# A change to a kernel

A Trainium2 kernel in Tile. Each change is traced through the code before it is run; then its result is given, and at the end why.

## The inputs

From the reference program:

~~~python
D_MODEL = 2048
BATCH = 1
SEQ = 256
DEPTH = 1
GRID_W = 64
CTX_LEN = 256
EPS = 1e-6
MLA_HEADS = 8
MLA_NOPE = 128
MLA_ROPE = 64
MLA_V = 128
MLA_Q_RANK = 512
MLA_KV_RANK = 512
MLA_SCALE = (MLA_NOPE + MLA_ROPE) ** -0.5
ROPE_BASE = 10000.0
NA_HEADS = 4
NA_HEAD_DIM = 128
NA_KH = 8
NA_KW = 16
NA_SCALE = NA_HEAD_DIM ** -0.5
FN_GROUPS = 4
FN_CH = 128
MLA_WIDTH = MLA_HEADS * MLA_V
NA_WIDTH = NA_HEADS * NA_HEAD_DIM
FN_WIDTH = FN_GROUPS * FN_CH
MIX_WIDTH = MLA_WIDTH + NA_WIDTH + FN_WIDTH
IN_SPLITS = (MLA_Q_RANK, MLA_KV_RANK, MLA_ROPE, NA_WIDTH, NA_WIDTH, NA_WIDTH, FN_WIDTH)
IN_COLS = sum(IN_SPLITS)
D_FF = 5632
CONV_W = 3
Q_BLOCK = 128
HEAD_DIM = 64
A_Q_HEADS = 16
A_KV_HEADS = 4
A_GROUP = A_Q_HEADS // A_KV_HEADS
WINDOW = 128
B_HEADS = 16
BLOCK = 128
D_FF_2 = ((8 * D_MODEL // 3 + 255) // 256) * 256
A_Q_W = A_Q_HEADS * HEAD_DIM
A_KV_W = A_KV_HEADS * HEAD_DIM
B_W = B_HEADS * HEAD_DIM
IN_WIDTH = sum(IN_SPLITS_2)
_drawn_inputs = setup_inputs
def setup_inputs(seed=0):
    out = dict(first_inputs(seed))
    for name, value in second_inputs(seed + 1).items():
        if name != "x":
            out[name + "_2"] = value
    return out
def setup_inputs(seed=0):
    import zlib
    import numpy as np
    out = dict(_drawn_inputs(seed))
    spreads = {}
    factors = {'g_attn': 7.577,
     'g_ffn': 3.292,
     'g_q': 8.0,
     'g_kv': 8.0,
     'na_rpb': 8.0,
     'conv_b': 4.058,
     'norm_mix_g_2': 5.144,
     'sink_logits_2': 17.777,
     'norm_ffn_g_2': 4.065,
     'norm_final_g_2': 7.653}
    for name, (base, spread) in spreads.items():
        noise = np.random.default_rng([zlib.crc32(name.encode()), seed]).standard_normal(out[name].shape)
        drawn = base * np.exp(spread * noise) if base else spread * noise
        out[name] = __import__('jax').numpy.asarray(drawn.astype(out[name].dtype))
    for name, factor in factors.items():
        out[name] = (out[name] * factor).astype(out[name].dtype)
    return out
~~~

## The kernel

This version passes the check below. Parts that the changes do not touch are left out, as marked.

~~~python
import numpy as np
import concourse.bass as bass
import concourse.tile as tile
from concourse import mybir
F32 = mybir.dt.float32
F32R = mybir.dt.float32r
AF = mybir.ActivationFunctionType
ALU = mybir.AluOpType
AX = mybir.AxisListType
PSUM = bass.MemoryType.PSUM
P = 128
T = 256
D = 2048
KD = D // P
# ... lines 15 to 26 left out
C_D3, C_M01, C_MNEG, C_TRI, C_NEG1 = 2242, 2626, 2754, 2882, 3010
C_END = 3138
V_B = 0
V_GATTN, V_GFFN, V_GFIN, V_NMIX, V_NFFN, V_NFIN = 96, 112, 128, 144, 160, 176
V_GQ, V_GKV = 192, 196
# ... lines 32 to 54 stand in the diff
            self.u_dma < self.nraw or self.free[self.u_dma - self.nraw]
        ):
            tag, ap, n, cuts = self.units[self.u_dma]
            t = self.rawp.tile([P, 2048], F32, tag="raw", name=f"raw{self.u_dma}")
# ... lines 59 to 142 stand in the diff
    def d1(q):
        for ct in range(16):
# ... lines 145 to 150 stand in the diff
            f1(i)
    for tag, n in (("qa", 8), ("ka", 2), ("va", 2), ("qb", 8), ("kb", 8), ("vb", 8), ("ga", 16)):
        for i in range(n):
            add(tag, a["w" + tag][i], H2)
    for i in range(16):
        add("gb", a["wgb"][i], H2)
        add("ya", a["wya"][i], H2)
# ... lines 158 to 172 left out
def emit(tc, nc, a, dump=lambda name, t: None):
    V, S, PE = nc.vector, nc.scalar, nc.tensor
    open_pools = []
    def pool(name, bufs=1, side="left", space=None):
        kw = dict(name=name, bufs=bufs, reuse_waits="tile")
        if space is not None:
            kw["space"] = space
        else:
            kw["side"] = side
        cm = tc.tile_pool(**kw)
        p = cm.__enter__()
        open_pools.append(cm)
        p_cm[id(p)] = cm
        return p
    p_cm = {}
    def close(p):
        cm = p_cm.pop(id(p))
        open_pools.remove(cm)
        cm.__exit__(None, None, None)
    def mm(out, l, r, start, stop, **kw):
        PE.matmul(out, l, r, start=start, stop=stop, **kw)
    def mm3(out, wh, wl, xh, xl, first, last, **kw):
        PE.matmul(out, wh, xh, start=first, stop=False, **kw)
        PE.matmul(out, wh, xl, start=False, stop=False, **kw)
        PE.matmul(out, wl, xh, start=False, stop=last, **kw)
    cpool = pool("const")
# ... lines 199 to 205 stand in the diff
            try:
                next(bgq[0])
                n -= 1
            except StopIteration:
                bgq.pop(0)
# ... lines 211 to 223 stand in the diff
    nc.gpsimd.dma_start(cst, a["cst"][:, 0:C_PERS])
    ident = cst[:, C_ID:C_ID + 128]
    ones = cst[:, C_ONE:C_ONE + 128]
    sel = cst[:, C_SEL:C_SEL + 2]
    vec = cpool.tile([P, V_END], F32, name="vec")
    nc.gpsimd.dma_start(vec, a["vec"])
    sinks = cpool.tile([P, 16], F32, name="sinks")
    nc.gpsimd.dma_start(sinks, a["sinks"].partition_broadcast(P))
    modc = cpool.tile([P, 64], F32, name="modc")
    small = pool("small", 4)
    keep = pool("keep")
    K8 = keep.tile([P, 8, T], F32R, name="K8")
    def rsqrt_tok(acc, ntt, psp, pstag, name):
        pm = psp.tile([P, 512], F32, tag=pstag, name=f"pm_{name}")
        for t in range(ntt):
            mm(pm[:, t:t + 1], acc[:, t * P:(t + 1) * P], ones[:, 0:1], True, True)
        return pm
    def rsqrt_of(src, n, inv_dim, y):
        m = small.tile([P, 4], F32, tag="rs_m", name="rs_m")
        s = small.tile([P, 4], F32, tag="rs_s", name="rs_s")
        t = small.tile([P, 4], F32, tag="rs_t", name="rs_t")
        m, s, t = m[:, :n], s[:, :n], t[:, :n]
        V.tensor_scalar(m, src, inv_dim, EPS, op0=ALU.mult, op1=ALU.add)
        S.activation(s, m, AF.Sqrt)
        V.reciprocal(y, s)
        V.tensor_tensor(t, y, y, ALU.mult)
        V.tensor_tensor(t, t, m, ALU.mult)
        V.tensor_scalar(t, t, -0.5, 1.5, op0=ALU.mult, op1=ALU.add)
        V.tensor_tensor(y, y, t, ALU.mult)
    def bcast_tok(y, ntt, psp, pstag, name):
        pb = psp.tile([P, 512], F32, tag=pstag, name=f"pb_{name}")
        for t in range(ntt):
            dg = small.tile([P, P], F32, tag="rs_d", name="rs_d", bufs=2)
# ... lines 257 to 269 stand in the diff
    Hh = hp.tile([P, KD, 512], F32R, name="Hh")
    Hl = hp.tile([P, KD, 512], F32R, name="Hl")
    xp = pool("xp", side="right")
    xc = xp.tile([P, KD, 512], F32, name="xc")
    s1 = pool("s1", 2, side="right")
    cvt = s1.tile([P, KD, 2], F32, name="cvt", bufs=1)
    nc.gpsimd.dma_start(cvt, a["cvt"])
    s32 = s1.tile([P, KD, 32], F32, name="s32", bufs=1)
    V.memset(s32, 0.0)
    for q in range(4):
        nc.sync.dma_start(xc[:, 4 * q:4 * q + 4], a["xc"][q])
# ... lines 281 to 292 stand in the diff
            S.activation(accx, xc[:, 0], AF.Square)
        else:
            sq = s1.tile([P, 512], F32, tag="h", name="sq")
            S.activation(sq, xc[:, k], AF.Square)
            V.tensor_tensor(accx, accx, sq, ALU.add)
    yx = small.tile([P, 4], F32, name="yx", bufs=1)
    pm = rsqrt_tok(accx, 4, psS, "s", "x")
    rsqrt_of(pm[:, 0:4], 4, 1.0 / D, yx)
    rxb = s1.tile([P, 512], F32, name="rxb", bufs=1)
# ... lines 302 to 329 stand in the diff
        mm(sps[:, 0:2], gsb[:, 0:128], sel, True, True)
        mm(sps[:, 2:4], gsb[:, 128:256], sel, True, True)
        ab = s1.tile([P, 4], F32, tag="ab", name="ab")
        V.tensor_scalar(ab[:, 0:2], sps[:, 0:2], b1[:, kt:kt + 1], vec[:, V_GATTN + kt:V_GATTN + kt + 1],
                        op0=ALU.add, op1=ALU.mult)
        V.tensor_scalar(ab[:, 2:4], sps[:, 2:4], vec[:, V_B + kt:V_B + kt + 1], None, op0=ALU.add)
        t = s1.tile([P, 512], F32, tag="h", name="xr")
# ... lines 337 to 347 left out
    kr = s2a.tile([P, 512], F32, name="kr")
    qn = s2a.tile([P, 4, T], F32, name="qn")
    kn = s2a.tile([P, 4, 512], F32, name="kn")
    vn = s2a.tile([P, 4, 512], F32, name="vn")
    rqb = s2a.tile([P, T], F32, name="rqb")
    rkb = s2a.tile([P, 512], F32, name="rkb")
    rkt = s2a.tile([P, 8], F32, name="rkt")
    s2f = pool("s2f", side="right")
    fT = s2f.tile([P, 4, T], F32, name="fT")
    rope = s2f.tile([P, 640], F32, name="rope")
# ... lines 358 to 391 stand in the diff
            mm(pm[:, 2 + t:3 + t], acck[:, t * P:(t + 1) * P], ones[:, 0:1], True, True)
# ... lines 393 to 400 stand in the diff
        k = 0
        for c in cuts:
            hi, lo = ws.take(tag)
            base = k
            while k < c:
                j = k - base
                h, l = (xh[k], xl[k]) if isinstance(xh, list) else (xh[:, k, 0:n1], xl[:, k, 0:n1])
                mm3(ps, hi[:, j * P:(j + 1) * P], lo[:, j * P:(j + 1) * P], h, l, k == 0, k == nk - 1)
                k += 1
    def gbank(name):
        return psg.tile([P, 512], F32, tag="g", name=name)
    ps = gbank("ps_kr")
    unit_T(ps, "kr", Hh, Hl, n1=512)
    S.copy(kr, ps)
    bg()
    for i in range(4):
# ... lines 417 to 423 stand in the diff
    for i in range(4):
# ... lines 425 to 441 stand in the diff
            for kk in range(2):
                k = 4 * i + 2 * c + kk
                for t in range(4):
# ... lines 445 to 452 stand in the diff
        else:
            V.tensor_copy(vn[:, t], pv[t])
    bg_all()
    dump("kr", kr)
    dump("fT", fT)
    dump("qn", qn)
    dump("kn", kn)
    dump("vn", vn)
    dump("rkt", rkt)
    close(s2w)
    close(hp)
    s3o = pool("s3o")
    qno = s3o.tile([P, 8, T], F32, name="qno")
    qro = s3o.tile([P, 4, T], F32, name="qro")
# ... lines 467 to 483 stand in the diff
    fp = pool("fp", 2)
    dft = fp.tile([P, 1280], F32, name="dft", bufs=1)
    nc.gpsimd.dma_start(dft, a["cst"][:, C_DFC:C_DFC + 1280])
    wfn = fp.tile([P, 4, P], F32, name="wfn", bufs=1)
# ... lines 488 to 491 left out
    def rotate(src, dst, psp, tag):
        pr = psp.tile([P, 512], F32, tag=tag, name="pr")
        mm(pr[:, 0:T], rotm, src, True, True)
        t1 = fp.tile([P, T], F32, tag="rt", name="rt")
        V.tensor_tensor(t1, pr[:, 0:T], sinb, ALU.mult)
        V.tensor_tensor(dst, src, cosb, ALU.mult)
        V.tensor_tensor(dst, dst, t1, ALU.add)
# ... lines 499 to 505 stand in the diff
            S.copy(sA, pa)
# ... lines 507 to 513 stand in the diff
            sB = fp.tile([P, T], F32, tag="fb", name="fb")
# ... lines 515 to 561 stand in the diff
                hi, lo = ws_u[k // 2]
# ... lines 563 to 573 stand in the diff
                hi, lo = ws_u[k // 2]
                o = (k % 2) * 512
# ... lines 576 to 584 stand in the diff
    dump("kno", kno)
# ... lines 586 to 601 stand in the diff
    mna = s4.tile([P, 64], F32, name="mna", bufs=1)
    nc.gpsimd.dma_start(mna, a["cst"][:, C_NA:C_NA + 64])
    for q in range(2):
        V.tensor_tensor(bm[:, q].rearrange("p h (r c) -> p (h r) c", c=64),
                        bm[:, q].rearrange("p h (r c) -> p (h r) c", c=64),
# ... lines 607 to 613 stand in the diff
            mx = small.tile([P, 1], F32, tag="mx", name="mx")
            V.reduce_max(mx, ps, axis=AX.X)
            nm = small.tile([P, 1], F32, tag="nm", name="nm")
            V.tensor_scalar(nm, mx, -scale, None, op0=ALU.mult)
            pr = s4.tile([P, 512], F32, tag="p", name="p")
            sm = small.tile([P, 1], F32, tag="sm", name="sm")
# ... lines 620 to 629 stand in the diff
                st["pt"] = s4.tile([P, 4, T], F32, tag="pt", name="pt", bufs=2)
            S.copy(st["pt"][:, :, qb * P:(qb + 1) * P], pt)
        def f2():
            if qb == 0:
                return
            o = pso.tile([P, 512], F32, tag="o", name="ps_o")
            for k in range(4):
# ... lines 637 to 642 stand in the diff
        for qb in range(2):
            def score(ps, h=h, qb=qb):
                mm(ps, qn[:, h, qb * P:(qb + 1) * P], kn[:, h], True, True)
            tasks.append(softmax_task(score, bm[:, qb, h], 1.0, vn, h, 8 + h, qb, st))
    for h in range(8):
        st = {}
        for qb in range(2):
            def score(ps, h=h, qb=qb):
                o = 64 * (h % 2)
# ... lines 652 to 672 stand in the diff
        nc.gpsimd.dma_start(X[:, 4 * q:4 * q + 4], a["xc"][q][:, :, 0:T])
    acc1 = xres.tile([P, T], F32, name="acc1")
    acc2 = xres.tile([P, T], F32, name="acc2")
    rb = xres.tile([P, T], F32, name="rb")
    rtok = xres.tile([P, 8], F32, name="rtok")
    gt1 = xres.tile([P, 16], F32, name="gt1")
# ... lines 679 to 682 left out
    def accum_sq(acc, src, first, wp, scale=None):
        if first:
            S.activation(acc, src, AF.Square, **({} if scale is None else {"scale": scale}))
        else:
            sq = wp.tile([P, T], F32, tag="sq", name="sq5")
            S.activation(sq, src, AF.Square, **({} if scale is None else {"scale": scale}))
            V.tensor_tensor(acc, acc, sq, ALU.add)
    for ct in range(16):
# ... lines 691 to 698 stand in the diff
            accum_sq(acc1, X[:, c], c == 0, w5)
    dump("X1", X)
    A2 = xres.tile([P, 16], F32, name="A2")
    B2 = xres.tile([P, 16], F32, name="B2")
    gt2 = xres.tile([P, 16], F32, name="gt2")
# ... lines 704 to 719 stand in the diff
    ap_ = pool("actp", 2, side="right")
    w6 = pool("w6", 2, side="right")
    for k in range(KD):
        t = w6.tile([P, T], F32, tag="ht", name="ht")
        V.scalar_tensor_tensor(t, X[:, k], A2[:, k:k + 1], rb, op0=ALU.mult, op1=ALU.mult)
        S.activation(Hh[:, k], t, AF.Identity, bias=B2[:, k:k + 1])
# ... lines 726 to 736 left out
        ps = psg.tile([P, 2, T], F32, tag="g", name="ps_up")
# ... lines 738 to 763 left out
    V.tensor_tensor(gg, vec[:, V_GFIN:V_GFIN + 16], vec[:, V_NMIX:V_NMIX + 16], ALU.mult)
    def finish1(ct):
        accum_sq(acc1, X[:, ct], ct == 0, w6)
        accum_sq(acc2, X[:, ct], ct == 0, w6, scale=vec[:, V_GFIN + ct:V_GFIN + ct + 1])
        g = gg[:, ct:ct + 1]
        S.activation(Hh[:, ct], X[:, ct], AF.Identity, scale=g)
# ... lines 770 to 775 stand in the diff
            ffn1_pair(p)
# ... lines 777 to 796 stand in the diff
    vb_ = bq.tile([P, 2, 1024], F32, name="vb")
    oap = pool("oap", side="right")
# ... lines 799 to 805 stand in the diff
    mneg = cb[:, 512:640]
    tri = cb[:, 640:768]
    neg1 = cb[:, 768:896]
    gap = c8.tile([P, 16, T], F32, name="ga")
# ... lines 810 to 817 stand in the diff
            if ct % 4 == 3:
                yield
    def proj_T(tag, n, dst, scale=None):
        for i in range(n):
# ... lines 822 to 827 stand in the diff
                else:
                    V.scalar_tensor_tensor(dst[:, i - 1:i + 1], gate2(ps), scale, bc2(rb), op0=ALU.mult, op1=ALU.mult)
            bg(1)
# ... lines 831 to 840 stand in the diff
                for kk in range(nk // 2):
                    k = nk * i + (nk // 2) * c + kk
# ... lines 843 to 853 stand in the diff
        o = 64 * half
# ... lines 855 to 861 stand in the diff
            s = w8.tile([P, 384], F32, tag="e0", name="sw")
            V.scalar_tensor_tensor(s, d3, slope, ps[:, 0:384], op0=ALU.mult, op1=ALU.add)
# ... lines 864 to 874 left out
            V.tensor_scalar(s[:, 0:128], s[:, 0:128], sm[:, 0:1], None, op0=ALU.mult)
# ... lines 876 to 882 stand in the diff
            S.copy(t, pt[:, 0:384])
            st["t", half] = t
        def f2():
            if half == 0:
                st["o"] = pso.tile([P, 512], F32, tag="o", name="ps_wo")
            t = st["t", half]
# ... lines 889 to 893 left out
            if half:
                split_out(st["o"][:, 0:T], oah[:, j], oal[:, j])
# ... lines 896 to 898 left out
    def stick_task(j, half, st):
# ... lines 900 to 906 stand in the diff
            e = w8.tile([P, 384], F32, tag="e0", name="ez")
            S.activation(e, z[:, 0:384], AF.Abs)
            S.activation(e, e, AF.Exp, scale=-1.0)
            S.activation(e, e, AF.Ln, bias=1.0)
            V.scalar_tensor_tensor(e, z[:, 0:384], 0.0, e, op0=ALU.max, op1=ALU.add)
            V.tensor_tensor(diag(e), diag(e), bc2(m01), ALU.mult)
# ... lines 913 to 923 left out
        def f2():
            if half == 0:
                st["o"] = pso.tile([P, 512], F32, tag="o", name="ps_so")
# ... lines 927 to 969 left out
    for i in range(16):
# ... lines 971 to 975 left out
        py = psg.tile([P, 2, T], F32, tag="g", name="ps_y")
        for b, (xh, xl) in enumerate(((oah, oal), (obh, obl))):
            hi, lo = ws.take("ya")
# ... lines 979 to 984 left out
    dump("merged", gap)
    close(obp)
    close(oap)
    close(bq)
    for k in range(KD):
        S.copy(Hh[:, k], gap[:, k])
# ... lines 991 to 1001 stand in the diff
    w9 = pool("w9", 2)
    for ct in range(16):
        if ct % 2 == 0:
            ps = psg.tile([P, 2, T], F32, tag="g", name="ps_out2")
        unit_T(ps[:, ct % 2], "out2", Hh, Hl)
# ... lines 1007 to 1016 left out
    ap_ = pool("actp2", 2, side="right")
    w6 = pool("w62", 2, side="right")
    acts = {}
    def ffn2_pair(p):
        q, j = divmod(p, 11)
        ah, al = act_tiles(q)
        ps = psg.tile([P, 2, T], F32, tag="g", name="ps_fin")
        for i in range(2):
# ... lines 1025 to 1031 stand in the diff
        S.activation(sg, u[:, 0], AF.Silu)
        t = w6.tile([P, T], F32, tag="ht", name="at2")
        V.tensor_tensor(t, sg, u[:, 1], ALU.mult)
        S.copy(ah[:, j], t)
        V.tensor_tensor(al[:, j], t, ah[:, j].bitcast(F32), ALU.subtract)
    def down2(q):
        ah, al = act_tiles(q)
        for ct in range(16):
# ... lines 1040 to 1042 left out
            if ct % 2:
                V.tensor_tensor(X[:, ct - 1:ct + 1], ps, X[:, ct - 1:ct + 1], ALU.add)
                if q == 3:
                    accum_sq(acc1, X[:, ct - 1], ct == 1, w6)
                    accum_sq(acc1, X[:, ct], False, w6)
    for p in range(12):
        ffn2_pair(p)
    for q in range(4):
        down2(q)
        for p in range(11 * (q + 1) + 1, min(11 * (q + 2) + 1, 44)):
# ... lines 1053 to 1064 stand in the diff
def constants():
    f4 = np.float32
    c = np.zeros((P, C_END), f4)
# ... lines 1068 to 1075 left out
    pos = np.arange(T)
# ... lines 1077 to 1087 left out
    st = np.clip(w - 8, 0, 48)
# ... lines 1089 to 1137 left out
    uq = w_uq[0].reshape(512, 8, 192)
    d["wuq"] = wide(np.concatenate([uq[:, :, 0:128].reshape(512, 1024), uq[:, :, 128:192].reshape(512, 512)], axis=1), 512, 4)
    ukv = w_ukv[0].reshape(512, 8, 256)
# ... lines 1141 to 1158 left out
    qa = w2[:, 0:1024].reshape(D, 16, 64)
# ... lines 1160 to 1195 left out
~~~

## The check

Each version is built for the chip and then run in the instruction-level simulator with its race detector on. The run must end, and the outputs must be finite and agree with the reference within bounds. A version can fail by a data race, a semaphore race, a deadlock, NaN or inf, wrong values, a read of memory that it has not written, or a refusal by the build. The simulator fills memory that was never written with NaN and refuses most reads of bytes that still belong to an earlier tile. Tile gives a tile its slot at its first write; tiles of one tag take their slots in the order in which the code first writes them, while other ready work may be reordered; a deadlock over slots is found when the kernel is built.

## Change 1, to the kernel above

~~~diff
--- before.py
+++ after.py
@@ -32,23 +32,27 @@
 V_CB = 200
 V_CW = 288
 V_END = 552
+NMAN = 16
 class Stream:
-    def __init__(self, nc, units, rawp, hip, lop, nraw, la):
+    def __init__(self, nc, units, rawp, hip, lop, nraw, la, auto):
+        self.auto = auto
         self.nc, self.units = nc, units
         self.rawp, self.hip, self.lop = rawp, hip, lop
         self.nraw, self.la = nraw, la
         self.u_dma = 0
         self.free = [False] * len(units)
         self.raw = {}
-        self.subs = []
-        self.rawseq = []
+        self.ops = []
+        self.subtag = []
         for u, (tag, ap, n, cuts) in enumerate(units):
             if cuts is None:
-                self.rawseq.append(u)
+                self.ops.append((tag, u, 0, n, True))
                 continue
             for i in range(len(cuts) - 1):
-                self.subs.append((u, cuts[i], cuts[i + 1], i == len(cuts) - 2))
-        self.s_split = self.s_take = self.r_take = 0
+                self.ops.append(("split", u, cuts[i], cuts[i + 1], i == len(cuts) - 2))
+                self.subtag.append(tag)
+        self.pos = self.s_split = self.s_take = 0
+        self.held = 0
         self.ready = {}
     def pump_dma(self):
         while self.u_dma < len(self.units) and (
@@ -59,84 +63,90 @@
             self.nc.sync.dma_start(t[:, :n], ap)
             self.raw[self.u_dma] = t
             self.u_dma += 1
-    def pump_split(self):
+    def release(self, u):
+        self.free[u] = True
+        del self.raw[u]
+        self.pos += 1
         self.pump_dma()
-        while self.s_split < min(self.s_take + self.la, len(self.subs)):
-            u, a, b, last = self.subs[self.s_split]
+    def pump(self):
+        self.pump_dma()
+        while self.pos < len(self.ops):
+            kind, u, a, b, last = self.ops[self.pos]
             if u not in self.raw:
                 break
             raw = self.raw[u]
-            hi = self.hip.tile([P, 1024], F32R, tag="hi", name=f"hi{self.s_split}")
-            lo = self.lop.tile([P, 1024], F32R, tag="lo", name=f"lo{self.s_split}")
-            n = b - a
-            self.nc.scalar.copy(hi[:, :n], raw[:, a:b])
-            self.nc.vector.tensor_tensor(lo[:, :n], raw[:, a:b], hi[:, :n].bitcast(F32), ALU.subtract)
-            self.ready[self.s_split] = (hi, lo)
-            self.s_split += 1
-            if last:
-                self.free[u] = True
-                del self.raw[u]
-                self.pump_dma()
-    def take(self, tag):
-        self.pump_split()
+            if kind == "split":
+                if self.s_split >= self.s_take + self.la:
+                    break
+                hi = self.hip.tile([P, 1024], F32R, tag="hi", name=f"hi{self.s_split}")
+                lo = self.lop.tile([P, 1024], F32R, tag="lo", name=f"lo{self.s_split}")
+                n = b - a
+                self.nc.scalar.copy(hi[:, :n], raw[:, a:b])
+                self.nc.vector.tensor_tensor(lo[:, :n], raw[:, a:b], hi[:, :n].bitcast(F32), ALU.subtract)
+                self.ready[self.s_split] = (hi, lo)
+                self.s_split += 1
+                if last:
+                    self.release(u)
+                else:
+                    self.pos += 1
+            elif kind == "auto":
+                self.auto(raw)
+                self.release(u)
+            else:
+                break
+    def take(self, tag, n=1):
+        self.s_take += self.held
+        self.held = n - 1
+        self.pump()
         s = self.s_take
-        assert self.units[self.subs[s][0]][0] == tag, (tag, self.units[self.subs[s][0]][0])
+        assert self.subtag[s] == tag, (tag, self.subtag[s])
         self.s_take += 1
-        self.pump_split()
-        return self.ready.pop(s)
+        self.pump()
+        if n == 1:
+            return self.ready.pop(s)
+        return [self.ready.pop(s + i) for i in range(n)]
     def take_raw(self, tag):
-        self.pump_split()
-        u = self.rawseq[self.r_take]
-        assert self.units[u][0] == tag, (tag, self.units[u][0])
+        self.pump()
+        kind, u, a, b, last = self.ops[self.pos]
+        assert kind == tag, (kind, tag)
         return self.raw[u]
     def done_raw(self):
-        u = self.rawseq[self.r_take]
-        self.r_take += 1
-        self.free[u] = True
-        del self.raw[u]
-        self.pump_dma()
+        self.release(self.ops[self.pos][1])
+        self.pump()
 def plan(a):
     units = []
     def add(tag, ap, cuts):
         units.append((tag, ap, cuts[-1] if cuts else ap.shape[-1], cuts))
     H2 = (0, 1024, 2048)
     HQ = (0, 768, 1408)
-    mods = [("mod", a["wmt"][i]) for i in range(64)]
-    def mod(n):
+    mods = [a["wmt"][i] for i in range(64)]
+    def mod(n, tag="auto"):
         for _ in range(n):
-            if mods:
-                units.append((mods[0][0], mods[0][1], 2048, None))
-                mods.pop(0)
+            units.append((tag, mods.pop(0), 2048, None))
     for kt in range(KD):
         add("wma", a["wma"][kt, 0], None)
         add("wma", a["wma"][kt, 1], None)
         if kt % 2 == 0:
             add("win1", a["win1"][kt // 2], H2)
     add("kr", a["wkr"], H2)
-    for i in range(4):
-        add("f", a["wf"][i], H2)
-        mod(1)
-    for i in range(4):
-        add("qn", a["wqn"][i], H2)
-        mod(1)
-    for i in range(4):
-        add("kn", a["wkn"][i], H2)
-        mod(2)
-    for i in range(4):
-        add("vn", a["wvn"][i], H2)
-        mod(2)
+    mod(1)
+    for tag, n, m in (("f", 4, 1), ("qn", 4, 1), ("kn", 4, 4), ("vn", 4, 4)):
+        for i in range(n):
+            add(tag, a["w" + tag][i], H2)
+            if m == 4:
+                mod(2)
+            elif i % 2:
+                mod(1)
     for i in range(3):
         add("uq", a["wuq"][i], H2)
-        mod(1)
     for i in range(4):
         add("ukv", a["wukv"][i], H2)
-        mod(2)
-    for i in range(16):
         mod(1)
+    mod(NMAN, "man")
     for i in range(16):
         add("out", a["wout"][i], H2)
-        mod(1)
-    assert not mods
+        if i % 2 and len(mods) > 16:
+            mod(1)
     def f1(p):
         add("up", a["wup"][2 * p], H2)
         add("up", a["wup"][2 * p + 1], H2)
@@ -145,6 +155,9 @@
             add("down", a["wdown"][q, ct], HQ)
     for i in range(12):
         f1(i)
+        if mods:
+            mod(min(2, len(mods)))
+    assert not mods
     for q in range(4):
         d1(q)
         for i in range(11 * (q + 1) + 1, min(11 * (q + 2) + 1, 44)):
@@ -199,7 +212,7 @@
     wraw = pool("wraw", 4)
     whi = pool("whi", 4)
     wlo = pool("wlo", 4)
-    ws = Stream(nc, plan(a), wraw, whi, wlo, 4, 3)
+    ws = Stream(nc, plan(a), wraw, whi, wlo, 4, 3, lambda raw: mod_mac(raw))
     bgq = []
     def bg(n=1):
         while n > 0 and bgq:
@@ -211,13 +224,12 @@
     def bg_all():
         while bgq:
             bg(1)
-    def pipe(tasks):
+    def pipe(tasks, lag=(0, 2, 3)):
         n = len(tasks)
-        depth = max(len(t) for t in tasks)
-        for tick in range(n + depth - 1):
-            for j in range(depth):
-                t = tick - j
-                if 0 <= t < n and j < len(tasks[t]):
+        for tick in range(n + lag[-1]):
+            for j in range(len(lag)):
+                t = tick - lag[j]
+                if 0 <= t < n:
                     tasks[t][j]()
             yield
     cst = cpool.tile([P, C_PERS], F32, name="cst")
@@ -257,13 +269,14 @@
             V.tensor_scalar(dg, ident, y[:, t:t + 1], None, op0=ALU.mult)
             mm(pb[:, t * P:(t + 1) * P], ones, dg, True, True)
         return pb[:, :ntt * P]
+    nmod = [0]
+    def mod_mac(raw):
+        i = nmod[0]
+        nmod[0] += 1
+        V.tensor_tensor_reduce(raw, raw, sb, 1.0, 0.0, ALU.mult, ALU.add, modc[:, i:i + 1])
     def mod_step():
-        raw = ws.take_raw("mod")
-        i = mod_step.i
-        mod_step.i += 1
-        V.tensor_tensor_reduce(raw, raw, sb, 1.0, 0.0, ALU.mult, ALU.add, modc[:, i:i + 1])
+        mod_mac(ws.take_raw("man"))
         ws.done_raw()
-    mod_step.i = 0
     sbp = pool("sbp", side="right")
     sb = sbp.tile([P, D], F32, name="sb")
     hp = pool("hp")
@@ -281,12 +294,35 @@
     ws.pump_dma()
     S.activation(s32[:, :, 0:2], cvt, AF.Silu)
     nc.gpsimd.dma_start(sb, a["crow"].partition_broadcast(P))
-    S.activation(sb, sb, AF.Silu)
-    psA = pool("psA", space=PSUM)
     psG = pool("psG", space=PSUM)
     psS = pool("psS", space=PSUM)
+    psA = pool("psA", space=PSUM)
     pcq = [psA.tile([P, 2, 256], F32, tag=f"cq{i}", name=f"pcq{i}") for i in range(2)]
     pckv = [psA.tile([P, 512], F32, tag=f"ck{i}", name=f"pck{i}") for i in range(4)]
+    def g1a(k):
+        hi, lo = ws.take("win1")
+        for j in range(4):
+            o = pcq[j // 2][:, j % 2]
+            for n, (l, r) in enumerate(((hi, Hh), (hi, Hl), (lo, Hh))):
+                mm(o, l[:, j * P:(j + 1) * P], r[:, k, 0:T], k == 0 and j % 2 == 0 and n == 0,
+                   k == KD - 1 and n == 2, skip_group_check=True)
+        for j in range(4):
+            mm3(pckv[j], hi[:, 512 + j * P:640 + j * P], lo[:, 512 + j * P:640 + j * P], Hh[:, k], Hl[:, k],
+                k == 0, k == KD - 1)
+    def gemv(kt):
+        gps = psG.tile([P, 256], F32, tag="g", name="gps")
+        for half in range(2):
+            raw = ws.take_raw("wma")
+            for kk8 in range(8):
+                kk = half * 8 + kk8
+                c = kk % 4
+                mm(gps[32 * c:32 * c + 32, :], s32[:, kk, :], raw[:, kk8 * 256:(kk8 + 1) * 256],
+                   kk < 4, kk >= 12, tile_position=(0, 32 * c))
+            ws.done_raw()
+        gsb = s1.tile([P, 256], F32, tag="gsb", name="gsb")
+        V.tensor_copy(gsb, gps)
+        return gsb
+    gsb0 = gemv(0)
     accx = s1.tile([P, 512], F32, name="accx", bufs=1)
     for k in range(KD):
         if k == 0:
@@ -302,28 +338,9 @@
     S.copy(rxb, bcast_tok(yx, 4, psS, "s", "x"))
     b1 = s1.tile([P, 16], F32, name="b1", bufs=1)
     V.tensor_scalar(b1, vec[:, V_B + 16:V_B + 32], 1.0, None, op0=ALU.add)
-    def g1a(k):
-        hi, lo = ws.take("win1")
-        for j in range(4):
-            o = pcq[j // 2][:, j % 2]
-            for n, (l, r) in enumerate(((hi, Hh), (hi, Hl), (lo, Hh))):
-                mm(o, l[:, j * P:(j + 1) * P], r[:, k, 0:T], k == 0 and j % 2 == 0 and n == 0,
-                   k == KD - 1 and n == 2, skip_group_check=True)
-        for j in range(4):
-            mm3(pckv[j], hi[:, 512 + j * P:640 + j * P], lo[:, 512 + j * P:640 + j * P], Hh[:, k], Hl[:, k],
-                k == 0, k == KD - 1)
+    S.activation(sb, sb, AF.Silu)
     for kt in range(KD):
-        gps = psG.tile([P, 256], F32, tag="g", name="gps")
-        for half in range(2):
-            raw = ws.take_raw("wma")
-            for kk8 in range(8):
-                kk = half * 8 + kk8
-                c = kk % 4
-                mm(gps[32 * c:32 * c + 32, :], s32[:, kk, :], raw[:, kk8 * 256:(kk8 + 1) * 256],
-                   kk < 4, kk >= 12, tile_position=(0, 32 * c))
-            ws.done_raw()
-        gsb = s1.tile([P, 256], F32, tag="gsb", name="gsb")
-        V.tensor_copy(gsb, gps)
+        gsb = gemv(kt) if kt else gsb0
         if kt:
             g1a(kt - 1)
         sps = psS.tile([P, 512], F32, tag="s", name="sps")
@@ -358,34 +375,31 @@
     nc.gpsimd.dma_start(rope, a["cst"][:, C_COS:C_COS + 640])
     cosb, sinb, rotm = rope[:, 0:256], rope[:, 256:512], rope[:, 512:640]
     s2b = pool("s2b", side="right")
-    cq = s2b.tile([P, 4, T], F32, name="cq")
-    ckv = s2b.tile([P, 4, 512], F32, name="ckv")
-    s2w = pool("s2w", 2, side="right")
-    for i in range(2):
-        S.copy(cq[:, 2 * i:2 * i + 2], pcq[i])
-    for i in range(4):
-        if i % 2:
-            S.copy(ckv[:, i], pckv[i])
-        else:
-            V.tensor_copy(ckv[:, i], pckv[i])
+    cqh, cql = K8[:, 0:4], K8[:, 4:8]
+    ckh = s2b.tile([P, 4, 512], F32R, name="ckh")
+    ckl = s2b.tile([P, 4, 512], F32R, name="ckl")
+    s2w = pool("s2w", 1, side="right")
+    accq = s2w.tile([P, T], F32, name="accq")
+    acck = s2w.tile([P, 512], F32, name="acck")
+    for k in range(4):
+        for src, h, l, acc, v0, n in ((pcq[k // 2][:, k % 2], cqh, cql, accq, V_GQ, T), (pckv[k], ckh, ckl, acck, V_GKV, 512)):
+            g = vec[:, v0 + k:v0 + k + 1]
+            S.activation(h[:, k], src, AF.Identity, scale=g)
+            V.scalar_tensor_tensor(l[:, k], src, g, h[:, k].bitcast(F32), op0=ALU.mult, op1=ALU.subtract)
+            if k == 0:
+                S.activation(acc, src, AF.Square)
+            else:
+                sq = s2w.tile([P, 512], F32, tag="sq", name="sq2", bufs=2)
+                S.activation(sq[:, :n], src, AF.Square)
+                V.tensor_tensor(acc, acc, sq[:, :n], ALU.add)
+    close(psA)
     close(psS)
     close(psG)
-    close(psA)
     psg = pool("psg", 3, space=PSUM)
-    psa = pool("psa", 1, space=PSUM)
-    dump("cq", cq)
-    dump("ckv", ckv)
+    pss = pool("pss", 3, space=PSUM)
+    pso = pool("pso", 2, space=PSUM)
     def latent_norms():
-        accq = s2w.tile([P, T], F32, name="accq", bufs=1)
-        acck = s2w.tile([P, 512], F32, name="acck", bufs=1)
-        for src, acc, n in ((cq, accq, T), (ckv, acck, 512)):
-            S.activation(acc, src[:, 0], AF.Square)
-            for k in range(1, 4):
-                sq = s2w.tile([P, 512], F32, tag="sq", name="sq2")
-                S.activation(sq[:, :n], src[:, k], AF.Square)
-                V.tensor_tensor(acc, acc, sq[:, :n], ALU.add)
-        yield
-        pm = psa.tile([P, 512], F32, tag="a0", name="pmq")
+        pm = pss.tile([P, 512], F32, tag="s", name="pmq")
         for t in range(2):
             mm(pm[:, t:t + 1], accq[:, t * P:(t + 1) * P], ones[:, 0:1], True, True)
         for t in range(4):
@@ -393,8 +407,8 @@
         rsqrt_of(pm[:, 0:4], 4, 1.0 / 512, rkt[:, 0:4])
         rsqrt_of(pm[:, 4:6], 2, 1.0 / 512, rkt[:, 4:6])
         yield
-        S.copy(rqb, bcast_tok(rkt[:, 0:2], 2, psa, "a1", "q"))
-        S.copy(rkb, bcast_tok(rkt[:, 2:6], 4, psa, "a2", "k"))
+        S.copy(rqb, bcast_tok(rkt[:, 0:2], 2, pss, "s", "q"))
+        S.copy(rkb, bcast_tok(rkt[:, 2:6], 4, pss, "s", "k"))
         yield
     bgq.append(latent_norms())
     def unit_T(ps, tag, xh, xl, nk=16, cuts=(8, 16), n1=T):
@@ -417,7 +431,6 @@
         if i % 2 == 0:
             ps = gbank("ps_f")
         unit_T(ps[:, (i % 2) * T:(i % 2 + 1) * T], "f", Hh, Hl)
-        mod_step()
         bg()
         if i % 2:
             S.copy(fT[:, i - 1:i + 1], ps.rearrange("p (a t) -> p a t", a=2))
@@ -425,17 +438,15 @@
         if i % 2 == 0:
             ps = gbank("ps_qn")
         unit_T(ps[:, (i % 2) * T:(i % 2 + 1) * T], "qn", Hh, Hl)
-        mod_step()
         bg()
         if i % 2:
             S.mul(qn[:, i - 1:i + 1], ps.rearrange("p (a t) -> p a t", a=2), NA_SCALE)
     for i in range(4):
         ps = gbank("ps_kn")
         unit_T(ps, "kn", Hh, Hl, n1=512)
-        mod_step()
-        mod_step()
         S.copy(kn[:, i], ps)
-    pv = [psa.tile([P, 512], F32, tag=f"a{t}", name=f"pv{t}") for t in range(4)]
+    pv = [pss.tile([P, 512], F32, tag="s", name=f"pv{t}") for t in range(3)]
+    pv.append(pso.tile([P, 512], F32, tag="o", name="pv3"))
     for i in range(4):
         for c in range(2):
             hi, lo = ws.take("vn")
@@ -445,8 +456,6 @@
                     for n, (l, r) in enumerate(((Hh, hi), (Hh, lo), (Hl, hi))):
                         mm(pv[t], l[:, k, t * P:(t + 1) * P], r[:, kk * 512:(kk + 1) * 512], k == 0 and n == 0,
                            k == 15 and n == 2)
-        mod_step()
-        mod_step()
     for t in range(4):
         if t % 2:
             S.copy(vn[:, t], pv[t])
@@ -467,17 +476,6 @@
     kno = s3o.tile([P, 8, 512], F32, name="kno")
     kro = s3o.tile([P, 512], F32, name="kro")
     vm = s3o.tile([P, 4, 1024], F32, name="vm")
-    s3l = pool("s3l")
-    cqh = s3l.tile([P, 4, T], F32R, name="cqh")
-    cql = s3l.tile([P, 4, T], F32R, name="cql")
-    ckh = s3l.tile([P, 4, 512], F32R, name="ckh")
-    ckl = s3l.tile([P, 4, 512], F32R, name="ckl")
-    for src, h, l, v0 in ((cq, cqh, cql, V_GQ), (ckv, ckh, ckl, V_GKV)):
-        for k in range(4):
-            g = vec[:, v0 + k:v0 + k + 1]
-            S.activation(h[:, k], src[:, k], AF.Identity, scale=g)
-            V.scalar_tensor_tensor(l[:, k], src[:, k], g, h[:, k].bitcast(F32), op0=ALU.mult, op1=ALU.subtract)
-    close(s2b)
     def split_out(ps_ap, h, l, eng_hi=None):
         S.copy(h, ps_ap)
         V.tensor_tensor(l, ps_ap, h.bitcast(F32), ALU.subtract)
@@ -499,7 +497,7 @@
     def fourier(g):
         st = {}
         def a0():
-            pa = psa.tile([P, 2, 256], F32, tag="a0", name="pfa")
+            pa = pss.tile([P, 2, 256], F32, tag="s", name="pfa")
             for t in range(2):
                 mm(pa[:, t], fT[:, g, t * P:(t + 1) * P], dfc, True, True)
             sA = fp.tile([P, 2, 256], F32, tag="fa", name="fa")
@@ -507,7 +505,7 @@
             st["a"] = sA
         def a1():
             sA = st["a"]
-            pb = psa.tile([P, 512], F32, tag="a1", name="pfb")
+            pb = pss.tile([P, 512], F32, tag="s", name="pfb")
             for t in range(2):
                 mm(pb[:, 0:T], sA[:, t, 0:128], dfl[:, t], t == 0, False)
                 mm(pb[:, 0:T], sA[:, t, 128:256], dsl[:, t], False, t == 1)
@@ -515,47 +513,45 @@
             V.tensor_copy(sB, pb[:, 0:T])
             st["b"] = sB
         def a2():
-            pc = psa.tile([P, 512], F32, tag="a2", name="pfc")
+            pc = pso.tile([P, 512], F32, tag="o", name="pfc")
             mm(pc[:, 0:T], wfn[:, g], st["b"], True, True)
             split_out(pc[:, 0:T], K8[:, g], K8[:, 4 + g])
         return [a0, a1, a2]
     def krope():
-        rotate(kr[:, 0:T], kro[:, 0:T], psa, "a3")
+        rotate(kr[:, 0:T], kro[:, 0:T], pso, "o")
         S.copy(kro[:, T:512], kr[:, T:512])
         yield
-    bgq.append(pipe([fourier(g) for g in range(4)]))
     bgq.append(krope())
-    bg(2)
     def bc2(x, n=2):
         return x.unsqueeze(1).to_broadcast([P, n, x.shape[-1]])
     def gate2(ps):
         return ps.rearrange("p (a t) -> p a t", a=2)
     for u in range(3):
-        ws_u = []
-        for c in range(2):
-            hi, lo = ws.take("uq")
-            ws_u.append((hi, lo))
-        pss = [gbank("ps_uq") for _ in range(2)]
+        ws_u = ws.take("uq", 2)
+        pu = [gbank("ps_uq") for _ in range(2)]
         for j in range(4):
             for k in range(4):
                 hi, lo = ws_u[k // 2]
                 o = (k % 2) * 512 + j * P
-                mm3(pss[j // 2][:, (j % 2) * T:(j % 2 + 1) * T], hi[:, o:o + P], lo[:, o:o + P], cqh[:, k], cql[:, k],
+                mm3(pu[j // 2][:, (j % 2) * T:(j % 2 + 1) * T], hi[:, o:o + P], lo[:, o:o + P], cqh[:, k], cql[:, k],
                     k == 0, k == 3)
             if j % 2:
                 if u < 2:
                     c0 = 4 * u + j - 1
-                    V.tensor_tensor(qno[:, c0:c0 + 2], gate2(pss[j // 2]), bc2(rqb), ALU.mult)
+                    V.tensor_tensor(qno[:, c0:c0 + 2], gate2(pu[j // 2]), bc2(rqb), ALU.mult)
                 else:
-                    V.tensor_tensor(qro[:, j - 1:j + 1], gate2(pss[j // 2]), bc2(rqb), ALU.mult)
-        mod_step()
+                    V.tensor_tensor(qro[:, j - 1:j + 1], gate2(pu[j // 2]), bc2(rqb), ALU.mult)
         bg(2)
-    for j in range(4):
-        rotate_src = fp.tile([P, T], F32, tag="rsrc", name="rsrc")
-        S.copy(rotate_src, qro[:, j])
-        rotate(rotate_src, qro[:, j], psa, "a4")
+    def qrope():
+        for j in range(4):
+            src = fp.tile([P, T], F32, tag="rsrc", name="rsrc")
+            S.copy(src, qro[:, j])
+            rotate(src, qro[:, j], pso, "o")
+            yield
+    bgq.append(qrope())
+    bgq.append(pipe([fourier(g) for g in range(4)]))
     for u in range(2):
-        ws_u = [ws.take("ukv") for c in range(2)]
+        ws_u = ws.take("ukv", 2)
         for j in range(4):
             ps = gbank("ps_uk")
             for k in range(4):
@@ -563,11 +559,9 @@
                 o = (k % 2) * 512 + j * P
                 mm3(ps, hi[:, o:o + P], lo[:, o:o + P], ckh[:, k], ckl[:, k], k == 0, k == 3)
             V.tensor_tensor(kno[:, 4 * u + j], ps, rkb, ALU.mult)
-        mod_step()
-        mod_step()
-        bg(2)
+            bg()
     for u in range(2):
-        ws_u = [ws.take("ukv") for c in range(2)]
+        ws_u = ws.take("ukv", 2)
         for t in range(4):
             ps = gbank("ps_uv")
             for k in range(4):
@@ -576,9 +570,7 @@
                 mm3(ps, ckh[:, k, t * P:(t + 1) * P], ckl[:, k, t * P:(t + 1) * P], hi[:, o:o + 512], lo[:, o:o + 512],
                     k == 0, k == 3)
             S.activation(vm[:, t, u * 512:(u + 1) * 512], ps, AF.Copy, scale=rkt[:, 2 + t:3 + t])
-        mod_step()
-        mod_step()
-        bg(2)
+            bg()
     bg_all()
     dump("qno", qno)
     dump("qro", qro)
@@ -586,16 +578,12 @@
     dump("kro", kro)
     dump("vm", vm)
     close(fp)
-    close(s3l)
+    close(s2b)
     close(s2f)
     op = pool("op", side="right")
     oh = op.tile([P, 12, T], F32R, name="oh")
     ol = op.tile([P, 12, T], F32R, name="ol")
-    close(psa)
-    close(psg)
-    pss_ = pool("pss", 3, space=PSUM)
-    pst = pool("pst", 3, space=PSUM)
-    pso = pool("pso", 2, space=PSUM)
+    S.preload_act_table_set("natural_log_exp_and_others")
     s4 = pool("s4", 3)
     bm = s4.tile([P, 2, 4, 256], F32, name="bm", bufs=1)
     nc.gpsimd.dma_start(bm, a["nab"])
@@ -607,7 +595,7 @@
                         mna.unsqueeze(1).to_broadcast([P, 16, 64]), ALU.add)
     def softmax_task(score, bias, scale, vsrc, h, ocol, qb, st):
         def f0():
-            ps = pss_.tile([P, 512], F32, tag="s", name="ps_s")
+            ps = pss.tile([P, 512], F32, tag="s", name="ps_s")
             score(ps)
             if bias is not None:
                 V.tensor_tensor(ps[:, 0:256], ps[:, 0:256], bias, ALU.add)
@@ -620,10 +608,10 @@
             S.activation(pr, ps, AF.Exp, bias=nm, scale=scale, accum_out=sm)
             rs = small.tile([P, 1], F32, tag="rsm", name="rsm")
             V.reciprocal(rs, sm)
-            V.tensor_scalar(pr, pr, rs, None, op0=ALU.mult)
+            S.mul(pr, pr, rs)
             st["p", qb] = pr
         def f1():
-            pt = pst.tile([P, 4, P], F32, tag="t", name="ps_t")
+            pt = psg.tile([P, 4, P], F32, tag="g", name="ps_t")
             for k in range(4):
                 PE.transpose(pt[:, k], st["p", qb][:, k * P:(k + 1) * P], ident)
             if qb == 0:
@@ -637,6 +625,7 @@
                 mm(o[:, 0:T], vsrc[:, k, h * P:(h + 1) * P], st["pt"][:, k], k == 0, k == 3)
             split_out(o[:, 0:T], oh[:, ocol], ol[:, ocol])
         return [f0, f1, f2]
+    n_man = nmod[0]
     tasks = []
     for h in range(4):
         st = {}
@@ -652,21 +641,14 @@
                 mm(ps, qno[:, h, qb * P:(qb + 1) * P], kno[:, h], True, False)
                 mm(ps, qro[o:o + 64, h // 2, qb * P:(qb + 1) * P], kro[o:o + 64], False, True)
             tasks.append(softmax_task(score, None, MLA_SCALE, vm, h, h, qb, st))
-    n = 0
-    for _ in pipe(tasks):
-        n += 1
-        if n % 3 != 0 and mod_step.i < 51:
+    for n, _ in enumerate(pipe(tasks)):
+        if n % 3 != 0 and nmod[0] < n_man + NMAN:
             mod_step()
-    while mod_step.i < 51:
+    while nmod[0] < n_man + NMAN:
         mod_step()
     dump("oh", oh.bitcast(F32))
     close(s4)
-    close(pso)
-    close(pst)
-    close(pss_)
     close(s3o)
-    psg = pool("psg5", 5, space=PSUM)
-    psa = pool("psa5", 1, space=PSUM)
     xres = pool("xres")
     X = xres.tile([P, KD, T], F32, name="X")
     for q in range(4):
@@ -691,8 +673,6 @@
         if ct % 2 == 0:
             ps = psg.tile([P, 512], F32, tag="g", name="ps_out")
         unit_T(ps[:, (ct % 2) * T:(ct % 2 + 1) * T], "out", o16[0], o16[1])
-        if mod_step.i < 64:
-            mod_step()
         for c in (ct - 1, ct) if ct % 2 else ():
             V.scalar_tensor_tensor(X[:, c], ps[:, (c % 2) * T:(c % 2 + 1) * T], gt1[:, c:c + 1], X[:, c],
                                    op0=ALU.mult, op1=ALU.add)
@@ -704,16 +684,14 @@
     V.tensor_tensor(A2, modc[:, 16:32], vec[:, V_B + 64:V_B + 80], ALU.add)
     V.scalar_tensor_tensor(A2, A2, 1.0, vec[:, V_GFFN:V_GFFN + 16], op0=ALU.add, op1=ALU.mult)
     V.tensor_tensor(B2, modc[:, 32:48], vec[:, V_B + 48:V_B + 64], ALU.add)
-    V.tensor_tensor(gt2, modc[:, 48:64], vec[:, V_B + 80:V_B + 96], ALU.add)
     close(w5)
     close(op)
     close(s2a)
-    close(sbp)
-    def norm_tok(acc, y, extra=None):
-        pm = rsqrt_tok(acc, 2, psa, "a0", "n")
+    def norm_tok(acc, y):
+        pm = rsqrt_tok(acc, 2, pss, "s", "n")
         rsqrt_of(pm[:, 0:2], 2, 1.0 / D, y)
     norm_tok(acc1, rtok[:, 0:2])
-    S.copy(rb, bcast_tok(rtok[:, 0:2], 2, psa, "a1", "n"))
+    S.copy(rb, bcast_tok(rtok[:, 0:2], 2, pso, "o", "n"))
     hp2 = pool("hp2", side="right")
     Hh = hp2.tile([P, KD, T], F32R, name="Hh2")
     Hl = hp2.tile([P, KD, T], F32R, name="Hl2")
@@ -770,6 +748,7 @@
         V.scalar_tensor_tensor(Hl[:, ct], X[:, ct], g, Hh[:, ct].bitcast(F32), op0=ALU.mult, op1=ALU.subtract)
     for p in range(12):
         ffn1_pair(p)
+    V.tensor_tensor(gt2, modc[:, 48:64], vec[:, V_B + 80:V_B + 96], ALU.add)
     for q in range(4):
         down1(q, finish1 if q == 3 else None)
         for p in range(11 * (q + 1) + 1, min(11 * (q + 2) + 1, 44)):
@@ -777,20 +756,20 @@
     dump("X2", X)
     close(w6)
     close(ap_)
-    norm_tok(acc1, rtok[:, 0:2])
-    pm = rsqrt_tok(acc2, 2, psa, "a0", "n2")
-    V.tensor_tensor(rtok[:, 6:8], rtok[:, 0:2], rtok[:, 0:2], ALU.mult)
-    V.tensor_tensor(rtok[:, 6:8], rtok[:, 6:8], pm[:, 0:2], ALU.mult)
-    rsqrt_of(rtok[:, 6:8], 2, 1.0 / D, rtok[:, 2:4])
-    V.tensor_tensor(rtok[:, 2:4], rtok[:, 2:4], rtok[:, 0:2], ALU.mult)
-    S.copy(rb, bcast_tok(rtok[:, 2:4], 2, psa, "a1", "n2"))
-    r1b = xres.tile([P, T], F32, name="r1b")
-    S.copy(r1b, bcast_tok(rtok[:, 0:2], 2, psa, "a1", "n1"))
-    close(psa)
-    close(psg)
-    psg = pool("psg8", 3, space=PSUM)
-    pss_ = pool("pss8", 3, space=PSUM)
-    pso = pool("pso8", 2, space=PSUM)
+    r1b = acc2
+    def norms2():
+        norm_tok(acc1, rtok[:, 0:2])
+        pm = rsqrt_tok(acc2, 2, pss, "s", "n2")
+        V.tensor_tensor(rtok[:, 6:8], rtok[:, 0:2], rtok[:, 0:2], ALU.mult)
+        V.tensor_tensor(rtok[:, 6:8], rtok[:, 6:8], pm[:, 0:2], ALU.mult)
+        rsqrt_of(rtok[:, 6:8], 2, 1.0 / D, rtok[:, 2:4])
+        V.tensor_tensor(rtok[:, 2:4], rtok[:, 2:4], rtok[:, 0:2], ALU.mult)
+        S.preload_act_table_set("natural_log_exp_and_others")
+        yield
+        S.copy(rb, bcast_tok(rtok[:, 2:4], 2, pso, "o", "n2"))
+        S.copy(r1b, bcast_tok(rtok[:, 0:2], 2, pso, "o", "n1"))
+        yield
+    bgq.append(norms2())
     bq = pool("bq", side="right")
     qb_ = bq.tile([P, 8, T], F32, name="qb")
     kb_ = bq.tile([P, 8, T], F32, name="kb")
@@ -799,7 +778,7 @@
     oah = K8
     oal = oap.tile([P, 8, T], F32R, name="oal")
     c8 = pool("c8")
-    cb = c8.tile([P, C_END - C_D3], F32, name="cb")
+    cb = sb[:, 0:C_END - C_D3]
     nc.gpsimd.dma_start(cb, a["cst"][:, C_D3:C_END])
     d3 = cb[:, 0:384]
     m01 = cb[:, 384:512]
@@ -810,8 +789,8 @@
     w8 = pool("w8", 2)
     aq = pool("aq")
     qa_ = aq.tile([P, 8, T], F32, name="qa")
-    ka_ = aq.tile([P, 2, T], F32, name="ka")
-    va_ = aq.tile([P, 2, 256], F32, name="va")
+    ka_ = sb[:, 1024:1536].rearrange("p (c t) -> p c t", t=T)
+    va_ = sb[:, 1536:2048].rearrange("p (c t) -> p c t", t=T)
     def resid2():
         for ct in range(16):
             V.scalar_tensor_tensor(X[:, ct], X[:, ct], vec[:, V_GFIN + ct:V_GFIN + ct + 1], r1b, op0=ALU.mult, op1=ALU.mult)
@@ -822,6 +801,8 @@
             if i % 2 == 0:
                 ps = psg.tile([P, 512], F32, tag="g", name="ps_" + tag)
             unit_T(ps[:, (i % 2) * T:(i % 2 + 1) * T], tag, Hh, Hl)
+            if tag == "qa":
+                bg(1)
             if i % 2:
                 if scale is None:
                     V.tensor_tensor(dst[:, i - 1:i + 1], gate2(ps), bc2(rb), ALU.mult)
@@ -831,10 +812,10 @@
     def proj_N(tag, ncol, nu, dst, c0):
         nk = 16 // nu
         if ncol == 512:
-            pss = [psg.tile([P, 512], F32, tag="g", name="ps_" + tag) for t in range(2)]
+            pn = [psg.tile([P, 512], F32, tag="g", name="ps_" + tag) for t in range(2)]
         else:
             one = psg.tile([P, 512], F32, tag="g", name="ps_" + tag)
-            pss = [one[:, 0:256], one[:, 256:512]]
+            pn = [one[:, 0:256], one[:, 256:512]]
         for i in range(nu):
             for c in range(2):
                 hi, lo = ws.take(tag)
@@ -843,11 +824,11 @@
                     for t in range(2):
                         for n, (l, r) in enumerate(((Hh, hi), (Hh, lo), (Hl, hi))):
                             st = k == 0 and n == 0 and (ncol == 512 or t == 0)
-                            mm(pss[t], l[:, k, t * P:(t + 1) * P], r[:, kk * ncol:(kk + 1) * ncol], st,
+                            mm(pn[t], l[:, k, t * P:(t + 1) * P], r[:, kk * ncol:(kk + 1) * ncol], st,
                                k == 15 and n == 2, skip_group_check=True)
             bg(1)
         for t in range(2):
-            S.activation(dst[:, t, c0:c0 + ncol], pss[t], AF.Copy, scale=rtok[:, 2 + t:3 + t])
+            S.activation(dst[:, t, c0:c0 + ncol], pn[t], AF.Copy, scale=rtok[:, 2 + t:3 + t])
     def win_task(j, half, st):
         h = HPAIRS[j][half]
         kv = h // 4
@@ -855,7 +836,7 @@
         slope = float(np.float32(2.0 ** (-(h + 1) / 2)))
         sk = sinks[:, h:h + 1]
         def f0():
-            ps = pss_.tile([P, 512], F32, tag="s", name="ps_w")
+            ps = pss.tile([P, 512], F32, tag="s", name="ps_w")
             kk = ka_[o:o + 64, kv // 2]
             mm(ps[:, 0:128], qa_[o:o + 64, j, 0:128], kk[:, 0:128], True, True)
             mm(ps[:, 128:384], qa_[o:o + 64, j, 128:256], kk, True, True)
@@ -876,7 +857,7 @@
             V.tensor_scalar(s[:, 128:384], s[:, 128:384], sm[:, 1:2], None, op0=ALU.mult)
             st["s", half] = s
         def f1():
-            pt = pss_.tile([P, 512], F32, tag="s", name="ps_wt")
+            pt = pss.tile([P, 512], F32, tag="s", name="ps_wt")
             for b in range(3):
                 PE.transpose(pt[:, b * P:(b + 1) * P], st["s", half][:, b * P:(b + 1) * P], ident)
             t = w8.tile([P, 384], F32, tag="e1", name="pw")
@@ -900,7 +881,7 @@
         h = 2 * j + half
         o = 64 * half
         def f0():
-            z = pss_.tile([P, 512], F32, tag="s", name="ps_z")
+            z = pss.tile([P, 512], F32, tag="s", name="ps_z")
             st["z", half] = z
             mm(z[:, 0:256], kb_[o:o + 64, j, 0:128], qb_[o:o + 64, j], True, True)
             mm(z[:, 256:384], kb_[o:o + 64, j, 128:256], qb_[o:o + 64, j, 128:256], False, True, skip_group_check=True)
@@ -991,11 +972,6 @@
         V.tensor_tensor(Hl[:, k], gap[:, k], Hh[:, k].bitcast(F32), ALU.subtract)
     close(w8)
     close(c8)
-    close(pso)
-    close(pss_)
-    close(psg)
-    psg = pool("psg9", 5, space=PSUM)
-    psa = pool("psa9", 1, space=PSUM)
     hp3 = pool("hp3")
     H3h = hp3.tile([P, KD, T], F32R, name="H3h")
     H3l = hp3.tile([P, KD, T], F32R, name="H3l")
@@ -1025,7 +1001,7 @@
             unit_T(ps[:, i], "fin", H3h, H3l)
         if p == 0:
             norm_tok(acc1, rtok[:, 4:6])
-            S.copy(rb, bcast_tok(rtok[:, 4:6], 2, psa, "a1", "n3"))
+            S.copy(rb, bcast_tok(rtok[:, 4:6], 2, pso, "o", "n3"))
         u = w6.tile([P, 2, T], F32, tag="u", name="u2")
         V.tensor_tensor(u, ps, bc2(rb), ALU.mult)
         sg = w6.tile([P, T], F32, tag="sg", name="sg2")
@@ -1053,12 +1029,12 @@
             ffn2_pair(p)
     dump("X4", X)
     norm_tok(acc1, rtok[:, 4:6])
-    S.copy(rb, bcast_tok(rtok[:, 4:6], 2, psa, "a1", "n4"))
+    S.copy(rb, bcast_tok(rtok[:, 4:6], 2, pso, "o", "n4"))
     for ct in range(16):
         V.scalar_tensor_tensor(X[:, ct], X[:, ct], vec[:, V_NFIN + ct:V_NFIN + ct + 1], rb, op0=ALU.mult, op1=ALU.mult)
         if ct % 4 == 3:
             nc.sync.dma_start(a["out"][:, ct - 3:ct + 1], X[:, ct - 3:ct + 1])
-    for p in (w6, ap_, hp3, psa, psg):
+    for p in (w6, ap_, hp3):
         close(p)
     while open_pools:
         open_pools.pop().__exit__(None, None, None)
~~~

### Trace

1. Hunks in order.
   - `Stream`: one ordered list `ops` with kinds split / auto / wma / man, `release`, `pump`, `take(tag, n)` with `held`.
   - `plan`: mods spread as "auto", 16 as "man", the last after `f1`.
   - `Stream(...)` gets a lambda; `pipe` gets `lag=(0, 2, 3)`.
   - `mod_mac`/`nmod` replace `mod_step.i`.
   - PSUM pools reordered to psG, psS, psA; `gemv(0)` hoisted; Silu of `sb` moved later.
   - `cqh, cql` become halves of `K8`; `ckh, ckl` in s2b; norm sums read PSUM directly.
   - PSUM becomes psg 3, pss 3, pso 2 to the end; `psa` goes.
   - s3l goes; `qrope` goes to the background, and the fourier append moves behind the uq loop.
   - Softmax: `S.mul(pr, pr, rs)`, `pt` from psg, a table preload.
   - `sbp` stays open; `cb`, `ka_`, `va_` are views of `sb`; `r1b = acc2`; `norms2` runs in the background.

2. Stream start. `gemv(0)` takes the two wma of kt 0. The second `done_raw` pumps: subs 0 and 1 of win1 split under limit 0+3, then wma(1,0) breaks. Does a later wma ever sit behind a blocked split? Before `g1a(2m-1)`, `gemv(2m)` meets subs 2m, 2m+1 with s_take = 2m-1, limit 2m+2, so both go. At kt=2: s_take 1, limit 4, subs 2 and 3. At kt=14: s_take 13, limit 16, subs 14 and 15. After kt=15, kr subs 16 and 17 fit under 15+3. No assert fires.

3. First auto follows kr. It reads `sb` after Silu? Pumping from `gemv(0)` stops at wma(1,0), and `S.activation(sb, sb, AF.Silu)` precedes the kt loop, so auto 0 comes after it. The lambda resolves `mod_mac` at call time.

4. `take(tag, 2)`. At s: limit s+3, then s_take = s+1 and limit s+4, so subs s..s+3 occupy the 4 hi/lo slots. The next call adds `held` = 1, s_take = s+2, and splits s+4 and later into slots whose readers are already emitted. The last ukv take leaves s_take one short; `take("out")` adds it.

5. Mod count: kr 1, f 2, qn 2, kn 8, vn 8 make 21; ukv 4 makes 25; man 16 makes 41; out odd units while more than 16 remain, 7, makes 48; after f1, 8 pairs make 64. `assert not mods` holds. The last auto before man is pumped in the last ukv take, so `n_man` = 25 and the loop stops at 41. `pipe` has 24+3 = 27 ticks, with a while loop for any remainder. gt1 needs columns 0..15 and A2/B2 16..47, the last of which precedes out unit 14. gt2 needs 48..63, which precede the splits of f1(8) and so are emitted before the moved gt2 line. `raw` is always loaded for the current unit, since `release` frees in order and pumps the DMA.

6. PSUM: psG 1 + psS 1 + psA 6 = 8 banks, closed psA, psS, psG, last in first out. Later 3+3+2 = 8. `pv` uses three "s" and one "o". `latent_norms` has finished by then: bg after kr, then four times in the f loop.

7. Latent split. `S.activation(h[:, k], src, ...)` and the `scalar_tensor_tensor` have one PSUM tensor input each, legal for ScalarE and VectorE by the Trainium skill's PSUM page. `acc` squares the ungained source. All reads precede `close(psA)`.

8. `K8` is also written by fourier's `split_out(..., K8[:, g], K8[:, 4 + g])`. Can that overwrite cqh before uq reads it? `bgq.append(pipe([fourier...` follows the uq loop, and ukv reads only ckh/ckl. The write-after-read is tracked. ckh/ckl last until `close(s2b)` after `bg_all`.

9. Space while hp is open, in bytes: raw/hi/lo 65536; hp 65536; sb 8192; K8 8192; s2a 25632; s2f 6656; s2b 16384; s2w 7168; cst (258 columns, as 2242-640-1280-64) 1032, vec 2208, sinks and modc 320. Sum 206856. `small` adds 1024 for rs_d and about 1300 for the rest padded: about 209200 against about 212,800. It fits.

10. Space late. `sb` adds 8192 for good, while cb 3584, r1b 1024 and ka/va 4096 go. With `aq` open that nets about -512. Once `aq` is closed it nets +3584, and obp and some w8 tags are in left-out lines, so that total cannot be formed. A residual doubt stays.

11. `pipe` lag 2: the softmax "p" tiles. f0(t) needs a third tile while t-1 and t-2 wait; bufs is 3. At t+1 the tile of t-2 has been read. `pt` bufs 2: f1(2h+2) allocates before f2(2h+1), two live. `mx`, `nm`, `sm`, `rsm` end inside f0.

12. Fourier "fa" has bufs 2 but three are wanted: at tick 2 `S.copy(sA, pa)` waits for fa(0), whose reader a1(0) comes later in the code. Is that a cycle? a1(0) needs sA(0), ready, and a `pss` slot after pa(2). pa(0) and pa(1) are released by copies into slots already granted; pa(2) holds one of three, pb(0) another. a1(0) can go ahead as ready work, releasing fa(0). No cycle.

13. Same for win "e0" (bufs 2): s(t) waits for transposes of s(t-2). pss order is ps(t-1), pt(t-3), ps(t), pt(t-2); pt(t-3) is freed by an ACT copy to "e1". e1 has t-3 and t-4 live, the older released by f2(t-4). No ring closes.

14. Stick: z is held across two ticks, so z(t), z(t-1), z(t-2) fill the 3 pss slots, and e0(t) waits for e(t-2). If f1 only accumulates into `st["z", half]`, it needs no new "s" slot and both clear. Most of f1 is left out, as are the call to `pipe` and the returned list; a fourth stage would be skipped. The visible f0 stores z and f2 opens the output, which fits three stages.

15. `norms2`: at qa i=0 the new `bg(1)` runs stage 1 and the closing `bg(1)` runs stage 2, so `rb` is emitted before its first use at i=1. `r1b = acc2` is written after `rsqrt_tok(acc2...)` reads it. `resid2` can only follow in the FIFO if it is appended after, since its definition comes later.

16. `sb` views: 0:896, 1024:1536, 1536:2048 do not overlap; the last `mod_mac` precedes the cb DMA. Shapes [P,2,256] match. The right stack stays last in first out with sbp at the bottom.

17. Operands: `S.mul(pr, pr, rs)` has a [P,1] scale, which an ACTIVATE accepts as a pointer operand. The preload names a set listed in the Trainium skill's ScalarE page; Copy and Identity are filler in every set. Renames `pu`, `pn` avoid shadowing `pss`.

18. Weighing: no printed line yields a fault. The riskiest access is the lag-2 reuse of `fa`/`e0` with two buffers; it closes because the reader a1(t-2)/f1(t-2) needs no slot held by the waiting writer and waits for no work queued behind it. Next come the K8 halves, closed by the late `bgq.append`. Remaining doubts are a slot cycle in the unseen stick f1 and late space. The forecast is a pass.

Verdict before the run: it passes the check (chance of passing: 72 in 100).

### Result

The version passed the check.

## Why change 1 passed

A near version deadlocked:

~~~text
DeadlockException: Deadlock detected!
Tile hi60_2673 (needed by I-2675, InstTensorCopy from kernel.py::83) is waiting for a slot of tag 'hi' of pool 'whi' (bufs=4); all of that tag's slots are held by hi56_2543, hi57_2599, hi58_2608, hi59_2664.
Tile raw89_2769 (needed by I-2770, InstDMACopy from kernel.py::62) is waiting for a slot of tag 'raw' of pool 'wraw' (bufs=4); all of that tag's slots are held by raw85_2603, raw86_2606, raw87_2668, raw88_2671.
If the tiles on a line above must be live at the same time, raise bufs= for their tag or give some of them another tag.
  line 1164, in kernel: with tile.TileContext(nc) as tc:
~~~

From that version to this one:

~~~diff
--- before.py
+++ after.py
@@ -53,4 +53,5 @@
                 self.subtag.append(tag)
         self.pos = self.s_split = self.s_take = 0
+        self.held = 0
         self.ready = {}
     def pump_dma(self):
@@ -94,5 +95,7 @@
             else:
                 break
-    def take(self, tag):
+    def take(self, tag, n=1):
+        self.s_take += self.held
+        self.held = n - 1
         self.pump()
         s = self.s_take
@@ -100,5 +103,7 @@
         self.s_take += 1
         self.pump()
-        return self.ready.pop(s)
+        if n == 1:
+            return self.ready.pop(s)
+        return [self.ready.pop(s + i) for i in range(n)]
     def take_raw(self, tag):
         self.pump()
@@ -523,8 +528,5 @@
         return ps.rearrange("p (a t) -> p a t", a=2)
     for u in range(3):
-        ws_u = []
-        for c in range(2):
-            hi, lo = ws.take("uq")
-            ws_u.append((hi, lo))
+        ws_u = ws.take("uq", 2)
         pu = [gbank("ps_uq") for _ in range(2)]
         for j in range(4):
@@ -550,5 +552,5 @@
     bgq.append(pipe([fourier(g) for g in range(4)]))
     for u in range(2):
-        ws_u = [ws.take("ukv") for c in range(2)]
+        ws_u = ws.take("ukv", 2)
         for j in range(4):
             ps = gbank("ps_uk")
@@ -560,5 +562,5 @@
             bg()
     for u in range(2):
-        ws_u = [ws.take("ukv") for c in range(2)]
+        ws_u = ws.take("ukv", 2)
         for t in range(4):
             ps = gbank("ps_uv")
~~~

The tight place is the first `ukv` pair, subs 56 and 57. `whi` has 4 slots and `la` is 3. In the near version two single takes move `s_take` to 58 before any matmul, so the limit is 61 and hi60 is emitted ahead of the readers of hi56. The message shows exactly that: hi60 waits and hi56 to hi59 hold the slots.

hi56 is read until the last `j`, but `bg()` now stands inside that loop. Likely the ring closes there: `S.copy(src, qro[:, j])` follows the blocked copy on ScalarE, the `rotate` matmul waits for it, and the later `j` matmuls follow on TensorE. The message names no matmul. raw89 is a follower: raw85 holds subs 60 and 61.

`take("ukv", 2)` raises `s_take` only to 57; `self.held = n - 1` defers the other step. The limit is 60, so hi56 to hi59 fill four slots, and hi60 comes with the next take, after the matmuls.

The original kernel also took singly. There untaken mods filled the raw window, so the third `ukv` unit was not loaded and `if u not in self.raw` stopped the split; rotations also ran before the loop. The rule comes from code and message.

The trace in hindsight. Step 4 decided it: splits s to s+3 fill the 4 slots, and the next call reuses slots whose readers are already emitted. It did not ask what two single takes would do, and step 18 ranked the `fa`/`e0` reuse as riskiest instead.

Step 5 is false in "The last auto before man is pumped in the last ukv take": the third of four `ukv` takes reaches limit 64, splits subs 62 and 63 and runs that auto. The count of 25 stands.

The constant widths in step 9 and most of stick f1 in step 14 rested on left-out lines. The pass settles both open doubts for this build and simulator: late space and a slot cycle in stick f1. A chip run is not run.

To carry over. When a prefetching take is called several times before its tiles are read, count the splits emitted before the first reader against the tag's `bufs`, and check whether work among the readers, newly interleaved or not, depends on an engine that the extra split blocks.
